# A change to a kernel

A Trainium2 kernel in raw Bass. Each change is traced through the code before it is run; then its result is given, and at the end why.

## The inputs

From the reference program:

~~~python
D_MODEL = 1024
BATCH = 1
SEQ = 256
DEPTH = 2
HEAD_DIM = 64
NA_HEADS = 8
DIFF_HEADS = 4
GQA_Q_HEADS = 8
GQA_KV_HEADS = 2
BRANCH_WIDTH = 512
N_BRANCHES = 3
D_FF = 2816
GRID_W = 64
NA_WIN_ROWS = 8
NA_WIN_COLS = 16
WINDOW = 128
BLOCK = 128
T5_BUCKETS = 32
T5_MAX_DIST = 128
T5_HEADS = DIFF_HEADS + GQA_Q_HEADS
NEG_INF = -1e30
EPS = 1e-6
PROJ_SPLITS = (
    NA_HEADS * HEAD_DIM, NA_HEADS * HEAD_DIM, NA_HEADS * HEAD_DIM,
    DIFF_HEADS * 2 * HEAD_DIM, DIFF_HEADS * 2 * HEAD_DIM, DIFF_HEADS * 2 * HEAD_DIM,
    GQA_Q_HEADS * HEAD_DIM, GQA_KV_HEADS * HEAD_DIM, GQA_KV_HEADS * HEAD_DIM,
)
W_IN_COLS = sum(PROJ_SPLITS)
PROJ_OFFSETS = tuple(sum(PROJ_SPLITS[:i + 1]) for i in range(len(PROJ_SPLITS) - 1))
DEPTH_2 = 1
CTX_LEN = 256
ATTN_HEADS = 8
ATTN_KV_HEADS = 2
GQA_GROUP = ATTN_HEADS // ATTN_KV_HEADS
RET_HEADS = 4
RET_QK_DIM = 64
RET_V_DIM = 128
ATTN_WIDTH = ATTN_HEADS * HEAD_DIM
RET_WIDTH = RET_HEADS * RET_V_DIM
PROJ_DIM = sum(PROJ_SIZES)
def setup_inputs(seed=0):
    out = dict(first_inputs(seed))
    for name, value in second_inputs(seed + 1).items():
        if name != "x":
            out[name + "_2"] = value
    return out
def setup_inputs(seed=0):
    import zlib
    import numpy as np
    out = dict(_drawn_inputs(seed))
    spreads = {}
    factors = {'b_gate': 8.0,
     'na_rpb': 3.671,
     'diff_subln_g': 3.543,
     'gqa_sink': 8.0,
     'b_ada_2': 5.007,
     'norm1_g_2': 3.627,
     'attn_q_norm_2': 8.0,
     'attn_k_norm_2': 8.0,
     'ret_gn_g_2': 5.542,
     'ret_gn_b_2': 8.0,
     'norm2_g_2': 3.077,
     'moe_b_grp_2': 8.0,
     'moe_b_exp_2': 7.673}
    for name, (base, spread) in spreads.items():
        noise = np.random.default_rng([zlib.crc32(name.encode()), seed]).standard_normal(out[name].shape)
        drawn = base * np.exp(spread * noise) if base else spread * noise
        out[name] = jnp.asarray(drawn.astype(out[name].dtype))
    for name, factor in factors.items():
        out[name] = (out[name] * factor).astype(out[name].dtype)
    return out
~~~

## The kernel

This version passes the check below. Parts that the changes do not touch are left out, as marked.

~~~python
import math
from contextlib import ExitStack
import numpy as np
import concourse.bass as bass
from concourse import mybir
ALU = mybir.AluOpType
ACT = mybir.ActivationFunctionType
F32 = mybir.dt.float32
FR = mybir.dt.float32r
U32 = mybir.dt.uint32
I32 = mybir.dt.int32
AX = mybir.AxisListType
P = 128
T = 256
TT = T // P
D = 1024
KD = D // P
DEPTH = 2
FF_BLOCKS = 2816 // 256
BR = 3
HD = 64
NA_H, DIFF_H, GQA_H = 8, 4, 8
# ... lines 23 to 29 stand in the diff
SLOTS = 64
QUAD = 4
BLOCKS = -(-((T * TOP_K + EXPERTS * (SLOTS - 1)) // SLOTS) // QUAD) * QUAD
# ... lines 33 to 37 left out
PIECE = 1024
LONG = 2 * PIECE
RING, RING_OVER, RING_RAW = 12, 7, RAW // 2
WORK = 4
CONST = {}
_at = 0
for _name, _n in (("ident", P), ("anti", P), ("na_mask", 64), ("rope_cos", T), ("rope_sin", T),
# ... lines 45 to 51 left out
VEC = {}
# ... lines 53 to 58 left out
def constants():
    c = np.zeros((P, CONST_N + 3 * P), np.float32)
    def put(name, a):
        at, n = CONST[name]
        c[:a.shape[0], at:at + n] = a
    put("ident", np.eye(P, dtype=np.float32))
    put("anti", np.eye(P, dtype=np.float32)[::-1])
# ... lines 66 to 68 left out
    put("na_mask", np.where((k >= start) & (k < start + 16), 0.0, NEG).astype(np.float32))
# ... lines 70 to 92 left out
    first = np.array([8, 12, 16, 23, 32, 46, 64, 91])
    large = 7 + np.sum(n[:, None] >= first[None], axis=1)
# ... lines 95 to 98 left out
    put("window", window)
    c[:, CONST_MOE:CONST_MOE + P] = np.arange(P)[:, None] < np.arange(P)[None]
    c[:, CONST_MOE + P:] = np.arange(2 * P)[None]
# ... lines 102 to 108 stand in the diff
        ADA_UNITS[_stage + (_b,)] = len(ADA_UNITS)
# ... lines 110 to 129 stand in the diff
        plan.extend([(kind, key, c, 0), (kind, key, c, 1)])
    def ffn(key):
        for b in range(FF_BLOCKS + 1):
            if b < FF_BLOCKS:
# ... lines 134 to 137 left out
    for l in range(DEPTH):
# ... lines 139 to 154 left out
        for kind in ("moe_gate", "moe_up", "moe_down"):
# ... lines 156 to 169 left out
    def step(self, k=1):
        self.n += k
        return self.n - 1
def build(nc, I, out):
    ctx = ExitStack()
    with ctx:
        def sb(name, shape, dt=F32):
            return ctx.enter_context(nc.sbuf_tensor(name, shape, dt))
        def ev(name):
            return ctx.enter_context(nc.semaphore(name))
# ... lines 180 to 182 left out
        W = sb("W", [P, RAW, PIECE])
        WH = sb("WH", [P, PAIRS, PIECE], FR)
        WL = sb("WL", [P, PAIRS, PIECE], FR)
# ... lines 186 to 232 left out
        def zone(*wanted):
            with ExitStack() as place_of:
                return [place_of.enter_context(nc.sbuf_tensor(*w)) for w in wanted]
        V, QK, yT, gT, Z, T5, S, PT, hh = zone(
# ... lines 237 to 248 stand in the diff
            place, slot, blocks, scan, first, ring_zone = zone(
            ("h2h", [P, TT, D], FR), ("h2l", [P, TT, D], FR), ("XT", [P, 2, KD, QUAD * SLOTS], F32),
            ("Sel", [P, TT, 2 * P], FR), ("Sel_a", [P, TT, 2 * P], F32), ("SelW", [P, 2, TT, P], F32),
            ("SelW_a", [P, TT, P], F32), ("SelT", [P, 2, T], F32),
            ("sgE", [P, 512], F32), ("hidE", [P, 512], F32), ("hidT", [P, HIDDEN, P], F32), ("yS", [P, D], F32),
            ("place", [P, TT, EXPERTS], F32), ("slot", [P, 3, TT, EXPERTS], F32), ("blocks", [P, EXPERTS], F32),
            ("scan", [P, 2, 2 * EXPERTS], F32), ("first", [P, EXPERTS], F32),
# ... lines 256 to 262 stand in the diff
        vrow = PT[:, 0, 0:256].rearrange("p (a n) -> p a n", a=2)
        padt = PT[:, 0, 256:384]
        lamrow = flat(T5[:, :, :])[:, 512:1024]
        lamprod = flat(T5[:, :, :])[:, 1024:1280]
        t5row = flat(T5[:, :, :])[0:12, 0:512]
        bucket = flat(T5[:, :, :])[0:32, 1280:1792]
# ... lines 269 to 271 left out
        VR = flat(T5[:, :, :])[:, 0:2048].rearrange("p (a n) -> p a n", a=4)
        VA = flat(V[:, :, :])[:, 0:512].rearrange("p (a n) -> p a n", a=4)
        raw = flat(Z[:, :, :]).rearrange("p (a n) -> p a n", a=6)
        WG = PT[:, 0, :].rearrange("p (k n) -> p k n", k=KD)
        tmpD = flat(mT[:, :, :])[:, 0:512]
        earlier, slot_no = moe_const[:, 0:P], moe_const[:, P:3 * P]
        def by_part(a, j):
            at = (j % 2) * 64
            return a[:, j // 2, :].rearrange("p (k m) -> p k m", k=KD)[:, :, at:at + 64]
        def const(name, rows=P):
            at, n = CONST[name]
            return C[0:rows, at:at + n]
        def col(name, k=0):
            return vec[:, VEC[name][0] + k:VEC[name][0] + k + 1]
        def cols(name):
            at, n = VEC[name]
            return vec[:, at:at + n]
# ... lines 289 to 294 stand in the diff
        loads = ev("setup_loads")
        xload = ev("x_load")
        cload = ev("ctx_load")
# ... lines 298 to 300 left out
        pair_used = ev("pair_used")
# ... lines 302 to 309 left out
        work_ready = ev("work_ready")
# ... lines 311 to 327 left out
        order = ev("dve_order")
        setup = ev("setup_ready")
        act_setup = ev("act_setup")
# ... lines 331 to 336 stand in the diff
        dpart = ev("decay_arg_ready")
        dexp = ev("decay_exp_ready")
# ... lines 339 to 371 left out
        moe_at = plan.index(("moe_gate", 0, 0, 0))
        rest_at = plan.index(("moe_gate", COMMON, 0, 0))
        def piece_place(i):
            if i < moe_at:
                return W[:, i % RAW, :], raw_loaded[i % RAW], 16 * (i // RAW + 1)
            n = (i - moe_at) % RING
            tile = ring_over[:, n, :] if n < RING_OVER else ring_zone[:, n - RING_OVER, :]
            return tile, ring_loaded[n], 16 * ((i - moe_at) // RING + 1)
# ... lines 380 to 386 left out
        def piece_source(kind, key, c, half):
            if kind == "ffn_down":
                w = I["ffn_w_down"][key[0], key[1]]
                at = (2 * c + half) * P
                return w[at:at + P, :].rearrange("(k p) n -> p k n", p=P)
# ... lines 392 to 395 left out
            elif kind in ("moe_gate", "moe_up"):
                w = I["moe_w_gate_2" if kind == "moe_gate" else "moe_w_up_2"][0, bass.ds(key, 1)]
                return w.rearrange("o (p k) n -> p (o k) n", k=KD)[:, 4 * c:4 * c + 4, :]
            elif kind == "moe_down":
                w = I["moe_w_down_2"][0, bass.ds(key, 1)]
# ... lines 401 to 406 left out
        def _(sp):
# ... lines 408 to 411 left out
            def spread(dst, src, n):
                row = bass.AP(tensor=src.tensor, offset=0, ap=[[0, P], [1, n]])
# ... lines 414 to 427 left out
            def load_ada(u):
                if ada_earlier(u) is not None:
                    sp.wait_ge(ada_used, ada_earlier(u) + 1)
                for l in range(DEPTH):
                    if u == min(a for (m, i, _), a in ADA_UNITS.items() if (m, i) == (l, 1)):
# ... lines 433 to 438 left out
            def first_experts(pieces):
                for n in pieces:
# ... lines 441 to 444 left out
                    if n < RING_RAW:
                        last = max(moe_at - RAW + (slot - moe_at) % RAW for slot in (2 * n, 2 * n + 1))
                        sp.wait_ge(plain_used, plain_no[last] + 1)
                    kind, e, c, half = plan[moe_at + n]
                    src = piece_source(kind, e, c, half)
                    tile, loaded, _ = piece_place(moe_at + n)
                    sp.dma_start(tile.rearrange("p (k n) -> p k n", k=src.shape[1]), src).then_inc(loaded, 16)
            def stream(first, last):
                expert = {}
                for i in range(first, last):
                    kind, key, c, half = plan[i]
                    if plan[i] == ("w_out2", 0, 2, 1):
                        first_experts(range(RING_RAW, RING_OVER))
                    if kind == "ffn_gate" and half == 0 and ada_unit(*key, c) is not None:
                        load_ada(ada_unit(*key, c))
                    back = i - (RING if i >= moe_at else RAW)
                    if back >= 0:
                        if back in split_no:
                            sp.wait_ge(low_ready, split_no[back] + 1)
                        else:
                            sp.wait_ge(plain_used, plain_no[back] + 1)
                    if kind == "moe_gate" and c == 0:
                        expert[key] = sp.value_load(expert_of[0:1, key:key + 1], min_val=0, max_val=EXPERTS - 1)
                    src = piece_source(kind, expert.get(key, key) if i >= moe_at else key, c, half)
                    tile, loaded, _ = piece_place(i)
                    sp.dma_start(tile.rearrange("p (k n) -> p k n", k=src.shape[1]), src).then_inc(loaded, 16)
                    if plan[i] == ("w_in2", 0, 0, 0):
                        sp.dma_start(moe_const[:, :], I["consts"][:, CONST_MOE:]).then_inc(moe_load, 16)
                        sp.wait_ge(m_ready, KD * DEPTH)
                        sp.dma_start(mod_scr.rearrange("(k p) -> p k", p=P), MOD[:, 24:32, 0], allow_slow_non_contiguous=True)\
                            .then_inc(shift_scr, 16)
                    if plan[i] == ("w_in2", 0, 5, 0):
                        sp.wait_ge(shift_scr, 16)
                        sp.dma_start(shift_of[:, :], mod_scr.rearrange("(p k) -> p k", k=KD)).then_inc(shift_load, 16)
                    if plan[i] == ("ffn_gate", (1, 1), 3, 0):
                        sp.dma_start(ctok, I["ctx_2"][0].rearrange("(a p) n -> p a n", p=P)).then_inc(cload, 16)
            def store_bias_rows():
                sp.wait_ge(pad_load, 16)
# ... lines 483 to 495 stand in the diff
            pads = padt[0:DEPTH * NA_H * NA_ROWS, 48:79]
# ... lines 497 to 509 stand in the diff
            stream(moe_at + RING, rest_at)
            with sp.If(sp.value_load(expert_of[0:1, 63:64], min_val=0, max_val=BLOCKS) > COMMON):
                stream(rest_at, len(plan))
# ... lines 513 to 522 left out
        def _(pe):
# ... lines 524 to 526 left out
            def mm(o, lhsT, rhs, start, stop, then=None, **kw):
                ins = nc.tensor.matmul(o, lhsT, rhs, start=start, stop=stop, skip_group_check=True, **kw)
                if then is not None:
                    ins.then_inc(then, 1)
                elif st["pairs"]:
                    ins.then_inc(pair_used, st["pairs"])
                    st["pairs"] = 0
                elif st["ada"]:
                    ins.then_inc(ada_used, st["ada"])
                    st["ada"] = 0
                elif st["plain"]:
                    ins.then_inc(plain_used, st["plain"])
                    st["plain"] = 0
                return ins
# ... lines 541 to 544 left out
            def begin():
                if turns.n >= WORK:
                    pe.wait_ge(work_free, turns.n - WORK + 1)
                return ps[:, turns.bank(), :]
            def dve_did(n):
                pe.wait_ge(work_free, n + 1)
            def take(kind):
                i = st["taken"]
                assert plan[i][0] == kind, (plan[i], kind)
                st["taken"] += 1
                if i in split_no:
                    n = split_no[i]
                    pe.wait_ge(low_ready, n + 1)
                    return split_place(n)[0:2]
                tile, loaded, count = piece_place(i)
                pe.wait_ge(loaded, count)
                return tile
# ... lines 562 to 565 left out
            def at(w, a, n=P):
# ... lines 567 to 570 left out
            def ada_rows(u):
                bank = begin()
# ... lines 573 to 580 left out
            def ada_columns(u):
                dve_did(ada_turn[u])
                bank = begin()
                for f in range(2):
                    mm(bank[:, 2 * f:2 * f + 2], ada_row[:, u % 2, f * P:(f + 1) * P], const("ada_sum"),
                       f == 0, f == 1, then=work_ready if f else None)
                turns.step()
            def squares_by_strip():
                for k in range(KD):
                    if k % 2 == 0:
                        pe.wait_ge(sq_ready, due(sq_ready))
                    at = k % 4 * 32
                    mm(ps[at:at + 32, 0, 0:T], ones[:, 0:32], mT[:, k, :], k < 4, k >= 4,
# ... lines 594 to 596 left out
                mm(ps[:, 1, 0:T], ones[:, :], rs[:, :], True, True, then=sum_ready)
            def turn_factor(l):
                pe.wait_ge(rstd_ready, 3 * l + 2)
# ... lines 600 to 619 stand in the diff
                    if k % 2 == 0:
                        pe.wait_ge(sq_ready, due(sq_ready))
                    mm(bank[:, 0:T], ones[:, :], mT[:, k, :], k == 0, k == KD - 1,
                       then=work_ready if k == KD - 1 else None)
                turns.step()
            def two_tiles(kind, bank, h_wait=False, then=None):
                for half in range(2):
                    w = take(kind)
                    for f in range(2):
                        for j in range(4):
# ... lines 630 to 632 left out
                            mm3(bank[:, f * T:(f + 1) * T], at(w, j * 256 + f * P), h_at(k),
                                half + f + j == 0, k == KD - 1, then=then if f and k == KD - 1 else None)
                    done_pair()
            def late_vectors():
                pe.wait_ge(loads, LOADED)
                bank = begin()
# ... lines 639 to 642 left out
                bank = begin()
                mm(bank[0:12, 0:512], table[:, :], bucket, True, True, then=work_ready)
                turns.step()
            def ffn(l, i):
                for b in range(FF_BLOCKS + 1):
                    if b < FF_BLOCKS:
                        two_tiles("ffn_gate", begin(), h_wait=b == 0, then=work_ready)
# ... lines 650 to 652 left out
                        two_tiles("ffn_up", begin(), then=work_ready)
# ... lines 654 to 658 left out
                    if ada_unit(l, i, b) is not None:
                        if ada_unit(l, i, b) == 0:
                            pe.wait_ge(act_setup, 3)
# ... lines 662 to 668 stand in the diff
                        for f in range(2):
                            w = take("ffn_down")
                            hid = at((hid_h[:, c % 2, :], hid_l[:, c % 2, :]), f * T, T)
                            for n in range(KD):
                                end = c == FF_BLOCKS - 1 and f == 1
                                mm3(ps[:, n // 2, (n % 2) * T:(n % 2 + 1) * T], at(w, n * P), hid,
# ... lines 675 to 678 left out
            bank = begin()
# ... lines 680 to 682 left out
            for b in range(4):
                bank = begin()
# ... lines 685 to 691 left out
            pe.wait_ge(setup, due(setup))
            for l in range(DEPTH):
                ffn(l, 0)
                proj = {}
                for c in range(15):
                    bank = begin()
                    if c not in (4, 5, 10, 11, 14):
                        two_tiles("w_in", bank, h_wait=c == 0, then=work_ready)
                    else:
                        for half in range(2):
                            w = take("w_in")
                            for j in range(4):
                                k = 4 * half + j
                                end = k == KD - 1
                                if c == 14:
                                    mm3(bank[:, 0:T], at(w, j * 256), h_at(k), k == 0, end)
                                n, v0 = (P, T) if c == 14 else (256, 0)
                                for tt in range(TT):
                                    mm3(bank[:, v0 + tt * n:v0 + (tt + 1) * n], h_at(k, tt * P, P),
                                        at(w, j * 256 + 256 - n, n), k == 0 and tt == 0 and c != 14, end,
# ... lines 712 to 722 left out
                for s in range(36):
                    if s < 24:
# ... lines 725 to 734 left out
                        bank = begin()
                        for q in range(TT):
                            mm(bank[:, q * T:(q + 1) * T], QK[base:base + 64, qt_, q * P:(q + 1) * P],
                               QK[base:base + 64, kt_, :], True, True, then=work_ready if q else None)
# ... lines 739 to 743 left out
                        for f in range(2):
                            for j in range(4):
                                last = i % 2 == 1 and j == 3
                                mm3(ps[:, m % 2, f * T:(f + 1) * T], at(w, j * 256 + f * P),
# ... lines 748 to 751 left out
                    if 0 <= j < 24:
# ... lines 753 to 760 left out
                        bank = begin()
# ... lines 762 to 768 left out
                    if 0 <= u < 24:
                        pe.wait_ge(p_ready, due(p_ready))
                        if u // 8 != 1 or u % 2 == 1:
                            bank = begin()
# ... lines 773 to 779 left out
                    if 0 <= u < 24 and (u // 8 != 1 or u % 2 == 1):
# ... lines 781 to 790 left out
                        bank = begin()
# ... lines 792 to 795 left out
                    if s == 18:
                        pe.wait_ge(sq_ready, due(sq_ready))
                        for j in range(2):
                            bank = begin()
                            mm(bank[:, 0:512], ones[:, :], QK[:, 2 * j:2 * j + 2, :], True, True, then=work_ready)
# ... lines 801 to 834 left out
            def product(ws, src, bank, g, got):
                for half, w in enumerate(ws):
                    for j in range(4):
# ... lines 838 to 841 left out
                        rows = [0, 1] if g not in (2, 3, 7, 8, 9, 10) else [0] if g in (2, 3) else []
# ... lines 843 to 884 left out
            for s in range(19):
                if s < 16:
# ... lines 887 to 889 left out
                    if s >= 2:
                        pe.wait_ge(exps, 24 * DEPTH + s - 1)
# ... lines 892 to 935 left out
            def logits_and_squares(b):
# ... lines 937 to 940 left out
                for k in (2 * b, 2 * b + 1):
                    at = k % 2 * 64
# ... lines 943 to 945 left out
                for k in (2 * b, 2 * b + 1):
                    at = k % 4 * 32
# ... lines 948 to 990 left out
            def gather(quad):
                pe.wait_ge(sel_ready, due(sel_ready))
                for g in range(4):
                    bank = begin()
                    for j in range(2):
                        k = 2 * g + j
                        for part in (h2h, h2l):
                            for tt in range(TT):
                                first, end = part is h2h and tt == 0, part is h2l and tt == 1
# ... lines 1000 to 1016 left out
            def hidden_product(kind, pair, x_idx=None):
                bank = begin()
                for j in range(2):
                    w = [take(kind) for e in range(2)]
                    for i in range(4):
                        k = 4 * j + i
                        for e in range(2):
                            if x_idx is not None and k % 2 + e == 0:
                                dve_did(x_idx - 3 + k // 2)
                            at = (pair % 2 * 2 + e) * SLOTS
# ... lines 1027 to 1037 left out
            def down_product():
                bank = [begin(), None]
                turns.step()
                bank[1] = begin()
                y_idx = turns.step()
                for j in range(2):
                    w = [take("moe_down") for e in range(2)]
                    for c in (2 * j, 2 * j + 1):
                        for half in range(2):
                            at = (c % 2) * D + half * 512
                            for e in range(2):
                                mm(bank[half][e * SLOTS:(e + 1) * SLOTS, :], hidT[:, c, e * SLOTS:(e + 1) * SLOTS],
                                   w[e][:, at:at + 512], c == 0, c == HIDDEN - 1,
# ... lines 1051 to 1053 left out
            def experts(first, last):
                x_idx = gather(first // QUAD)
                y_idx = None
                for pair in range(first // 2, last // 2):
# ... lines 1058 to 1065 left out
                    if pair == first // 2:
# ... lines 1067 to 1081 left out
            def last_squares(b):
                pe.wait_ge(last_x, b + 1)
                pe.wait_ge(sq_ready, due(sq_ready))
                for k in (2 * b, 2 * b + 1):
                    at = k % 4 * 32
                    mm(ps[at:at + 32, 0, 0:T], ones[:, 0:32], mT[:, k, :], k < 4, k >= 4,
# ... lines 1088 to 1107 left out
        def _(act):
# ... lines 1109 to 1114 left out
            def halves(free=0):
                while may_split(st["split"], st["used"], free):
# ... lines 1117 to 1119 left out
                    high, _, before = split_place(n)
# ... lines 1121 to 1142 left out
            def root():
                act.wait_ge(sum_ready, due(sum_ready))
                nc.scalar.activation(rs[:, :], ps[:, 1, 0:T], ACT.Sqrt, bias=eps[:, :], scale=1.0 / (32 * D))\
                    .then_inc(rms, 1)
            def norm(src, last=False, rs_free=0):
                for b in range(4):
                    act.wait_ge(x_tiles, due(x_tiles))
                    nc.scalar.activation(mT[:, 2 * b:2 * b + 2, :], src[:, 2 * b:2 * b + 2, :], ACT.Square).then_inc(sq_ready, 1)
# ... lines 1151 to 1157 left out
                nc.scalar.activation(rs[:, :], bank[:, 0:T], ACT.Sqrt, bias=eps[:, :], scale=1.0 / D).then_inc(rms, 1)
                turns.step()
            def set_up():
                act.wait_ge(setup, due(setup, 2))
# ... lines 1162 to 1164 left out
                nc.scalar.activation(lf[:, :], dect[:, :], ACT.Ln, bias=1.0).then_inc(act_setup, 1)
                nc.scalar.activation(sc_[:, :, 0], cols("c"), ACT.Silu)
                nc.scalar.activation(sc_[:, :, 1], cols("c_ctx"), ACT.Silu).then_inc(act_setup, 1)
            def ffn(l, i):
                for b in range(FF_BLOCKS):
# ... lines 1170 to 1179 left out
                    if b:
                        used(2)
                    turns.step()
# ... lines 1183 to 1198 stand in the diff
            rows(0, 56, 48, I["b_gate"].rearrange("l (k p) -> (l k) p", p=P))
            rows(0, 104, 2, I["diff_subln_g"])
            for half in range(2):
                act.dma_start(vrow[106:107, 0, half * 64:half * 64 + 64], I["attn_q_norm_2"]).then_inc(loads, 16)
                act.dma_start(vrow[107:108, 0, half * 64:half * 64 + 64], I["attn_k_norm_2"]).then_inc(loads, 16)
            rows(1, 0, 8, I["c_2"].rearrange("o (k p) -> (o k) p", p=P))
            rows(1, 8, 8, I["c_ctx_2"].rearrange("(k p) -> k p", p=P))
            rows(1, 16, 48, I["b_ada_2"].rearrange("o (k p) -> (o k) p", p=P))
            rows(1, 64, 8, I["norm1_g_2"].rearrange("o (k p) -> (o k) p", p=P))
            rows(1, 72, 8, I["norm2_g_2"].rearrange("o (k p) -> (o k) p", p=P))
            rows(1, 80, 8, I["final_norm_g_2"].rearrange("(k p) -> k p", p=P))
            rows(1, 88, 4, I["ret_gn_g_2"].rearrange("o (k p) -> (o k) p", p=P))
            rows(1, 92, 4, I["ret_gn_b_2"].rearrange("o (k p) -> (o k) p", p=P))
            turns.step(5)
            for l in range(DEPTH):
# ... lines 1214 to 1224 left out
                for s in range(36):
                    if s < 24:
# ... lines 1227 to 1230 left out
                        if s >= 16:
                            h = s - 16
                            for q in range(TT):
                                nc.scalar.activation(es[:, b, q:q + 1], sink[:, l * 8 + h:l * 8 + h + 1], ACT.Exp,
                                                     bias=nm[:, b, q:q + 1])
                        for q in range(TT):
                            ins = nc.scalar.activation(S[:, b, q * T:(q + 1) * T], S[:, b, q * T:(q + 1) * T], ACT.Exp,
                                                       bias=nm[:, b, q:q + 1], accum_out=sm[:, b, q:q + 1])
                        ins.then_inc(exps, 1)
                        if s % 2 == 1:
                            act.wait_ge(gate_scaled, due(gate_scaled))
                            for f in range(2):
                                t = s - 1 + f
                                g = gT[:, (t // 8 % 2) * 8 + t % 8, :]
                                ins = nc.scalar.activation(g, g, ACT.Tanh, bias=bgh[:, l * 24 + t:l * 24 + t + 1],
# ... lines 1246 to 1255 left out
                    if s == 18:
                        act.wait_ge(work_free, turns.n)
                        nc.scalar.activation(QK[:, 0:4, :], yT[:, 4:8, :], ACT.Square).then_inc(sq_ready, 1)
                        for j in range(2):
                            bank = look()
                            nc.scalar.activation(QK[:, 4 + 2 * j:6 + 2 * j, :], bank[:, 0:512], ACT.Sqrt,
                                                         bias=eps[:, :], scale=1.0 / P).then_inc(rms, 1)
# ... lines 1263 to 1269 stand in the diff
            turns.step()
            norm(xT)
            norm(cT, rs_free=turns.n)
# ... lines 1273 to 1279 left out
            def side(kind, piece):
                if kind == "ss":
                    n = 512 if piece in (0, 1) else 256
                    bank = look()
                    nc.scalar.activation(PT[:, piece % 2, 0:n], bank[:, 0:n], ACT.Sqrt, bias=eps[:, :],
# ... lines 1285 to 1299 left out
            def decay(h):
                ctxd, own = Dm[:, h, 0:2, :], Dm[:, h, 2:4, :]
                dist = const("distance").rearrange("p (a t) -> p a t", a=2)
                act.wait_ge(dpart, due(dpart))
                nc.scalar.activation(ctxd, dist, ACT.Exp, bias=lf256[:, h:h + 1], scale=lf[:, h:h + 1])
                nc.scalar.activation(tmpD.rearrange("p (a t) -> p a t", a=2), dist, ACT.Exp,
                                     bias=lf256[:, 4 + h:5 + h], scale=dect[:, 4 + h:5 + h])
                nc.scalar.activation(own, own, ACT.Exp).then_inc(dexp, 1)
            decay(0)
            for s in range(19):
                if s % 4 == 1 and s // 4 + 1 < 4:
                    decay(s // 4 + 1)
                if s < 16:
                    b = s % 4
                    act.wait_ge(smax, due(smax))
                    nc.scalar.activation(S[:, b, :], ps[:, 2 + s % 2, :], ACT.Exp, bias=nm[:, b, 0:1],
# ... lines 1316 to 1329 left out
            for j in range(2):
                bank = look()
                nc.scalar.activation(S[:, j, :], bank[:, 0:512], ACT.Sqrt, bias=eps[:, :], scale=1.0 / P).then_inc(rms, 1)
# ... lines 1333 to 1347 left out
            nc.scalar.activation(rstd_of[:, :], ps[:, 1, 0:TT], ACT.Sqrt, bias=eps[:, :],
# ... lines 1349 to 1358 left out
            def experts(first, last):
                turns.step(4)
                for pair in range(first // 2, last // 2):
# ... lines 1362 to 1365 left out
                    turns.step(pair == first // 2)
# ... lines 1367 to 1383 left out
            nc.scalar.activation(rstd_of[:, :], ps[:, 1, 0:TT], ACT.Sqrt, bias=eps[:, :], scale=1.0 / (32 * D))\
# ... lines 1385 to 1391 left out
        def _(dve):
# ... lines 1393 to 1396 left out
            def take():
                dve.wait_ge(work_ready, turns.n + 1)
                return ps[:, turns.bank(), :]
            def give(ins):
                ins.then_inc(work_free, 1)
                return turns.step()
            def given():
                dve.wait_ge(work_free, turns.n)
            def link(ins):
                ins.then_inc(order, 1)
                dve.wait_ge(order, due(order))
            def rests(free=0):
                while may_split(st["split"], st["used"], free):
# ... lines 1410 to 1412 left out
                    high, low, _ = split_place(n)
# ... lines 1414 to 1422 left out
            def update(b, scale):
                dve.wait_ge(acc_ready, due(acc_ready))
                x2 = flat(xT[:, 2 * b:2 * b + 2, :])
# ... lines 1426 to 1448 left out
            def factor_by_two():
                return rstd[:, :].rearrange("p (a t) -> p a t", a=1).to_broadcast([P, 2, T])
            def norm(src, dst, gain, shift=None, pairs=False, last=False):
# ... lines 1452 to 1460 left out
                for k in range(KD):
                    ins = v.scalar_tensor_tensor(out=dst[:, k, :], in0=src[:, k, :], scalar=gain(k), in1=rstd[:, :],
# ... lines 1463 to 1472 left out
            def residual(scale, waited=False):
                if not waited:
                    dve.wait_ge(acc_ready, due(acc_ready))
                for b in range(4):
                    x2 = flat(xT[:, 2 * b:2 * b + 2, :])
# ... lines 1478 to 1490 left out
            def ada_columns(u):
                bank = take()
                bias = cols("b_ada")[:, 2 * u:2 * u + 2].rearrange("p (a n) -> p a n", n=1).to_broadcast([P, 2, 2])
                give(v.tensor_tensor(MOD[:, 2 * u:2 * u + 2, :], bank[:, 0:4].rearrange("p (a n) -> p a n", n=2),
                                     bias, ALU.add))
            def late_vectors():
# ... lines 1497 to 1500 left out
                for l in range(DEPTH):
# ... lines 1502 to 1512 left out
                for l in range(DEPTH):
# ... lines 1514 to 1518 left out
                v.tensor_scalar(dec[:, :], dec[:, :], 0.0, None, ALU.min).then_inc(setup, 1)
            def late_factors():
# ... lines 1521 to 1524 left out
                for l in range(DEPTH):
                    link(v.tensor_tensor(neglam[:, l:l + 1], lamt[:, 4 + 2 * l + 1:4 + 2 * l + 2],
# ... lines 1527 to 1541 stand in the diff
                    if b == 0:
                        used(2)
                        norm_factor()
# ... lines 1545 to 1558 left out
                    if (l, i, b) == (0, 0, LATE_BLOCK + 2):
                        late_factors()
                    if ada_unit(l, i, b) is not None:
# ... lines 1562 to 1568 stand in the diff
                    ada_columns(ada_unit(l, i, FF_BLOCKS - 1))
                used(2)
            v.memset(ones[:, :], 1.0).then_inc(setup, 1)
# ... lines 1572 to 1579 left out
            for b in range(4):
                bank = take()
                give(v.tensor_copy(flat(xT[:, 2 * b:2 * b + 2, :]), bank))
                given()
                v.tensor_copy(rt[:, 0, b:b + 1], eps[:, :]).then_inc(x_tiles, 1)
            for k in range(KD):
                low(k, lambda k: col("norm_g", k))
            rests(free=2)
# ... lines 1588 to 1594 stand in the diff
                        used(2)
                        norm_factor()
                    bank = take()
# ... lines 1598 to 1600 left out
                    if c in (4, 5, 10, 11):
                        at = (c - 4) * 256 if c < 6 else 512 + (c - 10) * 256
                        for tt in range(TT):
                            ins = v.tensor_scalar(V[:, tt, at:at + 256], bank[:, tt * 256:(tt + 1) * 256],
                                                  rstd_of[:, tt:tt + 1], None, ALU.mult)
                        give(ins)
                    elif c == 14:
                        v.tensor_tensor(QK[:, 20, :], bank[:, 0:T], rstd[:, :], ALU.mult)
                        v.tensor_tensor(QK[0:64, 21, :], bank[64:128, 0:T], rstd[0:64, :], ALU.mult)
                        v.tensor_tensor(QK[64:128, 21, :], bank[0:64, 0:T], rstd[64:128, :], ALU.mult)
# ... lines 1611 to 1614 left out
                    else:
                        tile = {0: 0, 1: 2, 2: 4, 3: 6, 6: 8, 7: 10, 8: 12, 9: 14, 12: 16, 13: 18}[c]
                        scale = HD ** -0.5 if c in (0, 1, 6, 7, 12, 13) else 1.0
                        give(v.scalar_tensor_tensor(out=QK[:, tile:tile + 2, :], in0=by_two(bank), scalar=scale,
                                                    in1=factor_by_two(), op0=ALU.mult, op1=ALU.mult))
                for s in range(36):
                    if s < 24:
                        branch, i, b = s // 8, s % 8, s % 4
                        bank = take()
                        table_b = Z[:, i, :] if branch == 0 else T5[:, i // 2 if branch == 1 else 4 + i, :]
# ... lines 1625 to 1663 left out
                    if s == 18:
                        for j in range(2):
                            take()
                            dve.wait_ge(rms, due(rms))
                            r2 = flat(QK[:, 4 + 2 * j:6 + 2 * j, :])
                            give(v.reciprocal(r2, r2))
                            given()
                            for h in (2 * j, 2 * j + 1):
                                v.scalar_tensor_tensor(
                                    out=yT[:, 4 + h, :], in0=yT[:, 4 + h, :], scalar=subg[:, l:l + 1],
                                    in1=QK[:, 4 + h, :], op0=ALU.mult, op1=ALU.mult).then_inc(yn_ready, 1)
                    if s < 24:
# ... lines 1676 to 1698 left out
                        if s % 2 == 1:
                            dve.wait_ge(gate_ready, due(gate_ready))
                            g = flat(gT[:, (branch % 2) * 8 + i - 1:(branch % 2) * 8 + i + 1, :])
# ... lines 1702 to 1704 left out
                if l + 1 < DEPTH:
# ... lines 1706 to 1709 left out
            def scaled(src, dst):
# ... lines 1711 to 1714 left out
                factor = rstd[:, :].rearrange("p (a t) -> p a t", a=1).to_broadcast([P, KD, T])
                return v.tensor_tensor(dst, src, factor, ALU.mult)
            norm(xT, xT, lambda k: col("final_g", k), pairs=True)
            for b in range(4):
                bank = take()
                give(v.tensor_copy(flat(cT[:, 2 * b:2 * b + 2, :]), bank))
# ... lines 1721 to 1736 left out
            def both(dst, swapped, src):
                v.tensor_copy(QK[0:64, swapped, :], src[64:128])
                return v.tensor_copy(QK[64:128, swapped, :], src[0:64])
# ... lines 1740 to 1772 left out
            for g in range(13):
# ... lines 1774 to 1784 left out
                elif g <= 10:
                    a = 2 if g in (7, 9) else 0
                    at = 0 if g in (7, 8) else 256
# ... lines 1788 to 1843 left out
            for j in range(2):
                v.tensor_copy(flat(mT[:, 2 * j:2 * j + 2, :]), ps[:, j, :]).then_inc(gn_ready, 1)
# ... lines 1846 to 1850 left out
            for j in range(2):
# ... lines 1852 to 1860 left out
                for h in (2 * j, 2 * j + 1):
                    v.tensor_tensor(yT[:, 4 + h, :], mT[:, h, :], QK[:, 14 + h, :], ALU.mult).then_inc(m_ready, 1)
# ... lines 1863 to 2096 left out
        def _(pool):
# ... lines 2098 to 2118 left out
~~~

## The check

Each version is built for the chip and then run in the instruction-level simulator with its race detector on. The run must end, and the outputs must be finite and agree with the reference within bounds. A version can fail by a data race, a semaphore race, a deadlock, NaN or inf, wrong values, a read of memory that it has not written, or a refusal by the build. The simulator fills memory that was never written with NaN and refuses most reads of bytes that still belong to an earlier tile. The race detector takes semaphore waits and drains, with what follows from them, as order. Queue order serves between TensorE's matmuls and transposes, except in the row-tile case below; on another engine it does not order a compute instruction's write after an earlier compute instruction's read, whatever the distance. It also counts as data races, when nothing orders them, two engines on one PSUM bank and 32-partition quadrant, reads included; two matmuls from different row tiles of one tiling mode into one bank and quadrant; and two Pool instructions in which different Q7 cores both read or both write the same 16 partitions, the cores being counted from each operand's start partition. A wait on an engine's compute instruction covers its earlier compute instructions. Most reads of SBUF or PSUM bytes last written under another tensor's name are refused, padding included.

## Change 1, to the kernel above

~~~diff
--- before.py
+++ after.py
@@ -23,7 +23,7 @@
 NEG = -1e30
 EPS = 1e-6
 NA_ROWS = 7
-NA_RUN = 5 * P + 64
+NA_ROW = NA_ROWS * P
 EXPERTS, GROUPS, PER_GROUP = 32, 4, 8
 TOP_K = 2
 HIDDEN = 512 // P
@@ -102,7 +102,6 @@
     return c
 ADA_BLOCKS = (((0, 0), (4, 6, 8, 10)), ((0, 1), (1, 2, 4, 5, 7, 8, 10)), ((1, 0), (1, 2, 4, 5, 7, 8, 10)),
               ((1, 1), (1, 3, 4, 6, 7, 9)))
-ADA_ALONE = 4
 ADA_UNITS = {}
 for _stage, _blocks in ADA_BLOCKS:
     for _b in _blocks:
@@ -110,20 +109,15 @@
 def ada_unit(l, i, b):
     return ADA_UNITS.get((l, i, b))
 def ada_buffer(u):
-    return 0 if u < ADA_ALONE else u % 2
+    return u % 2
 def ada_loads(u):
     return sum(ada_buffer(a) == ada_buffer(u) for a in range(u + 1))
 def ada_earlier(u):
     same = [a for a in range(u) if ada_buffer(a) == ada_buffer(u)]
     return same[-1] if same else None
 LATE_BLOCK, LATE_TURNS = 1, 2
-STORE_AT, T5_AT, NA_AT = 20, 23, (28, 33)
-def bias_tables(l, i, b):
-    if i or not 3 <= b < FF_BLOCKS:
-        return []
-    tables = [("t5", h) for h in range(12)] + [("na", h) for h in range(NA_H)]
-    at = 3 * (b - 3)
-    return [t for t in tables[at:at + 3] if l == 0 or t[0] == "na"]
+STORE_AT, REPEAT_AT, T5_AT, NA_AT = 20, (36, 42), 50, 56
+NA_SHIFTS = 64
 def stream_plan():
     plan = []
     def add(kind, key, c):
@@ -237,12 +231,9 @@
             ("V", [P, TT, 1152], F32), ("QK", [P, 22, T], F32), ("yT", [P, 12, T], F32), ("gT", [P, 16, T], F32),
             ("Z", [P, NA_H, 6 * 64], F32), ("T5", [P, 12, 3 * P], F32), ("S", [P, 4, 2 * T], F32),
             ("PT", [P, 2, 2 * T], F32), ("hh", [P, KD, T], FR))
-        _, R5, ada_a = zone(("V_and_QK", [P, TT * 1152 + 22 * T], F32), ("R5", [P, 12, 3 * P], F32),
-                            ("ada_a", [P, 2, PIECE], F32))
-        ada_b = zone(("up_to_ada_b", [P, TT * 1152 + 22 * T + 12 * 3 * P - 2 * PIECE], F32),
-                     ("ada_b", [P, 2, PIECE], F32))[1]
+        _, ada_a, ada_b = zone(("V_and_QK", [P, TT * 1152 + 22 * T], F32), ("ada_a", [P, 2, PIECE], F32),
+                               ("ada_b", [P, 2, PIECE], F32))
         ada_w = (ada_a, ada_b)
-        R5 = R5[:, :, :]
         hid_h, hid_l = zone(("hid_h", [P, 2, 2 * T], FR), ("hid_l", [P, 2, 2 * T], FR))
         hT = zone(("gap", [P, ZONE // 4], F32), ("hT", [P, KD, T], F32))[1]
         h2h, h2l, XT, Sel, Sel_a, SelW, SelW_a, SelT, sgE, hidE, hidT, yS, \
@@ -256,7 +247,6 @@
             ("ring_zone", [P, RING - RING_OVER, LONG], F32))
         flat = lambda a: a.rearrange("p a b -> p (a b)")
         sg, hid_f = S[:, 0:2, :], S[:, 2:4, :]
-        R = flat(QK[:, :, :]).rearrange("p (h n) -> p h n", h=NA_H)
         xtok = flat(mT[:, :, :]).rearrange("p (a n) -> p a n", a=TT)
         ctok = flat(yT[:, 0:8, :]).rearrange("p (a n) -> p a n", a=TT)
         otok = flat(mT[:, :, :]).rearrange("p (a n) -> p a n", a=TT)
@@ -289,6 +279,16 @@
         ident, anti = const("ident"), const("anti")
         na_scr = nc.dram_tensor("na_scr", (DEPTH * NA_H * NA_ROWS, P), F32, kind="Internal").ap()
         t5_scr = nc.dram_tensor("t5_scr", (12, 512), F32, kind="Internal").ap()
+        na_rep = nc.dram_tensor("na_rep", (DEPTH * NA_H, NA_SHIFTS, NA_ROW), F32, kind="Internal").ap()
+        t5_rep = nc.dram_tensor("t5_rep", (12, P, 512), F32, kind="Internal").ap()
+        def load_na(queue, l):
+            for half in range(2):
+                first = l * NA_H * NA_SHIFTS * NA_ROW + (1 - half) * P + NA_SHIFTS - 1
+                for h in range(NA_H):
+                    src = bass.AP(tensor=na_rep.tensor, offset=first + h * NA_SHIFTS * NA_ROW,
+                                  ap=[[NA_ROW - 1, NA_SHIFTS], [P, 6], [1, 64]])
+                    queue.dma_start(Z[half * 64:half * 64 + 64, h, :].rearrange("p (a n) -> p a n", a=6), src)\
+                        .then_inc(r_load, 16)
         mod_scr = nc.dram_tensor("mod_scr", (D,), F32, kind="Internal").ap()
         LOADED = 16 * 27
         first_loads = ev("first_loads")
@@ -331,6 +331,7 @@
         pad_ready = ev("pad_ready")
         pad_load = ev("pad_load")
         scr = ev("scratch_written")
+        repeated = ev("scratch_repeated")
         r_load = ev("shifted_load")
         t5_load = ev("t5_shifted_load")
         t5r = ev("t5_rows_ready")
@@ -483,13 +484,13 @@
                 sp.dma_start(na_scr, padt[0:DEPTH * NA_H * NA_ROWS, :]).then_inc(scr, 16)
                 sp.wait_ge(t5r, due(t5r))
                 sp.dma_start(t5_scr, t5row).then_inc(scr, 16)
+            def repeat_rows(scratch, rows, n):
+                return bass.AP(tensor=scratch.tensor, offset=0, ap=[[n, rows.shape[0]], [0, rows.shape[1]], [1, n]])
             def load_t5():
-                sp.wait_ge(scr, due(scr, 32))
-                src = bass.AP(tensor=t5_scr.tensor, offset=0, ap=[[1, P], [512, 12], [1, 3 * P]])
-                sp.dma_start(R5, src).then_inc(t5_load, 16)
-            def load_na(half):
-                src = bass.AP(tensor=na_scr.tensor, offset=half * P, ap=[[1, 64], [NA_ROWS * P, NA_H], [1, NA_RUN]])
-                sp.dma_start(R[half * 64:half * 64 + 64, :, :], src).then_inc(r_load, 16)
+                sp.wait_ge(repeated, 32)
+                sp.wait_ge(setup, 2)
+                src = bass.AP(tensor=t5_rep.tensor, offset=P - 1, ap=[[511, P], [P * 512, 12], [1, 3 * P]])
+                sp.dma_start(T5[:, :, :], src).then_inc(t5_load, 16)
             stream(0, RAW)
             later_loads()
             sp.wait_ge(pad_ready, due(pad_ready))
@@ -497,13 +498,16 @@
             sp.dma_start(pads, I["na_rpb"][:, :, 4:11, :]).then_inc(pad_load, 16)
             stream(RAW, STORE_AT)
             store_bias_rows()
-            stream(STORE_AT, T5_AT)
+            stream(STORE_AT, REPEAT_AT[0])
+            sp.wait_ge(scr, due(scr, 32))
+            sp.dma_start(t5_rep, repeat_rows(t5_scr, t5_rep, 512)).then_inc(repeated, 16)
+            stream(REPEAT_AT[0], REPEAT_AT[1])
+            sp.dma_start(na_rep, repeat_rows(na_scr, na_rep, NA_ROW)).then_inc(repeated, 16)
+            stream(REPEAT_AT[1], T5_AT)
             load_t5()
-            stream(T5_AT, NA_AT[0])
-            load_na(0)
-            stream(NA_AT[0], NA_AT[1])
-            load_na(1)
-            stream(NA_AT[1], moe_at)
+            stream(T5_AT, NA_AT)
+            load_na(sp, 0)
+            stream(NA_AT, moe_at)
             first_experts(range(RING_OVER, RING))
             first_experts(range(RING_RAW))
             sp.wait_ge(table_ready, 1)
@@ -600,20 +604,6 @@
                 for tt in range(TT):
                     mm(ps[:, 0, tt:tt + 1], rstd[0:1, tt * P:(tt + 1) * P], ones[0:1, 0:1], tt == 0, tt == 1,
                        then=turned_ready if tt else None)
-            def bias(l, i, b):
-                for kind, h in bias_tables(l, i, b):
-                    if h == 0 and kind == "t5":
-                        pe.wait_ge(t5_load, 16)
-                    if h == 0 and kind == "na":
-                        pe.wait_ge(r_load, 32 * (l + 1))
-                    bank = begin()
-                    if kind == "t5":
-                        mm(bank[:, 0:384], anti, R5[:, h, :], True, True, then=work_ready)
-                    else:
-                        src = R[:, h, 0:640].rearrange("p (a n) -> p a n", n=P)[:, :, 0:64]
-                        mm(bank[:, 0:320], anti, src, True, True)
-                        mm(bank[:, 320:384], anti, R[:, h, 640:704], True, True, then=work_ready)
-                    turns.step()
             def norm():
                 bank = begin()
                 for k in range(KD):
@@ -662,7 +652,6 @@
                         ada_rows(ada_unit(l, i, b))
                     if ada_unit(l, i, b - 1) is not None:
                         ada_columns(ada_unit(l, i, b - 1))
-                    bias(l, i, b)
                     if b:
                         c = b - 1
                         pe.wait_ge(hid_ready, due(hid_ready))
@@ -1183,16 +1172,10 @@
                     if (l, i, b) == (0, 0, LATE_BLOCK):
                         turns.step(LATE_TURNS)
                     turns.step((ada_unit(l, i, b) is not None) + (ada_unit(l, i, b - 1) is not None))
-                    turns.step(len(bias_tables(l, i, b)))
                     if b:
                         used(2)
                 turns.step(ada_unit(l, i, FF_BLOCKS - 1) is not None)
                 used(2)
-            def load_na_bias(l):
-                for half in range(2):
-                    first = (l * NA_H * NA_ROWS + half) * P
-                    src = bass.AP(tensor=na_scr.tensor, offset=first, ap=[[1, 64], [NA_ROWS * P, NA_H], [1, NA_RUN]])
-                    act.dma_start(R[half * 64:half * 64 + 64, :, :], src).then_inc(r_load, 16)
             def rows(tile, at, n, src):
                 act.dma_start(vrow[at:at + n, tile, :], src).then_inc(loads, 16)
             rows(0, 48, 8, I["final_g"].rearrange("(k p) -> k p", p=P))
@@ -1263,7 +1246,7 @@
                             turns.step()
                 round_and_square(lambda k: col("norm_g", l * 24 + 16 + k), ahead=True)
                 if l + 1 < DEPTH:
-                    load_na_bias(l + 1)
+                    load_na(act, l + 1)
                 ffn(l, 1)
             norm(xT)
             turns.step(4)
@@ -1527,15 +1510,12 @@
                                          lamt[:, 4 + 2 * l:4 + 2 * l + 1], ALU.subtract))
                     link(v.tensor_tensor(neglam[:, l:l + 1], neglam[:, l:l + 1], const("lam_init")[:, l:l + 1],
                                          ALU.subtract))
-            def bias(l, i, b):
-                for kind, h in bias_tables(l, i, b):
-                    bank = take()
-                    if kind == "t5":
-                        give(v.tensor_copy(T5[:, h, :], bank[:, 0:384]))
-                    else:
-                        mask = const("na_mask").rearrange("p (a n) -> p a n", a=1).to_broadcast([P, 6, 64])
-                        give(v.tensor_tensor(Z[:, h, :].rearrange("p (a n) -> p a n", a=6),
-                                             bank[:, 0:384].rearrange("p (a n) -> p a n", a=6), mask, ALU.add))
+            def mask_columns(l, h):
+                if h == 0:
+                    dve.wait_ge(r_load, 16 * 2 * NA_H * (l + 1))
+                mask = const("na_mask").rearrange("p (a n) -> p a n", a=1).to_broadcast([P, 6, 64])
+                z = Z[:, h, :].rearrange("p (a n) -> p a n", a=6)
+                return v.tensor_tensor(z, z, mask, ALU.add)
             def ffn(l, i):
                 for b in range(FF_BLOCKS):
                     used(2)
@@ -1562,7 +1542,6 @@
                         ada_rows(ada_unit(l, i, b))
                     if ada_unit(l, i, b - 1) is not None:
                         ada_columns(ada_unit(l, i, b - 1))
-                    bias(l, i, b)
                     if b:
                         used(2)
                 if ada_unit(l, i, FF_BLOCKS - 1) is not None:
@@ -1588,7 +1567,11 @@
             for l in range(DEPTH):
                 ffn(l, 0)
                 update_and_split(0.5, lambda k: col("norm_g", l * 24 + 8 + k))
+                if l == 0:
+                    dve.wait_ge(t5_load, 16)
                 for c in range(15):
+                    if 2 <= c < 2 + NA_H:
+                        link(mask_columns(l, c - 2))
                     if c != 1:
                         used(2)
                     if c == 0:
~~~

### Trace

1. Hunks in the diff's order.
- `NA_RUN` becomes `NA_ROW = NA_ROWS * P` = 896.
- `ADA_ALONE` goes, so `ada_buffer(u)` is `u % 2` for every unit. `bias_tables` goes. `REPEAT_AT` and `NA_SHIFTS` appear, and `T5_AT` and `NA_AT` get new values.
- Zone: `R5` goes. `ada_a` and `ada_b` now lie directly behind V and QK. The view `R` goes.
- New DRAM scratch `na_rep` (16, 64, 896) and `t5_rep` (12, 128, 512), with `load_na` writing Z and raising `r_load`.
- New semaphore `repeated`.
- SP: `repeat_rows`, `load_t5` writing T5, and new stream cut points 36, 42, 50 and 56.
- PE, ACT and DVE: `bias` and its turns are removed. ACT calls `load_na(act, l + 1)`. DVE gains `mask_columns` and a wait on `t5_load`.

2. Do the NA addresses give the old table? The old Z[p] was R[127-p] through `anti`. For p = 0 that is R row 127, half 1, p' = 63, source column 128 + 63 + 128a + n. The new half 0, q = 0 starts at (1-0)*128 + 63 = 191, the same. For q = 63 the step of 895 gives row 63, column 191 - 63 = 128, the old p = 63 value. Half 1, q = 0 starts at 63, and the old p = 64 read R row 63 of half 0, column 63. The largest column is 191 + 640 + 63 = 894, below 896. The 64 shifts fit.

3. Do the T5 addresses agree? Offset 127 with step 511 is row q, column 127 - q. At q = 127 the column is 0; at q = 0 the last is 127 + 383 = 510, inside 512. The old value was R5[127-p], column 127 - p + n. Equal. The head step P*512 = 65536 matches `t5_rep`.

4. Are the repeats complete before they are read? `repeat_rows` covers 16 x 64 x 896 and 12 x 128 x 512 with source step 0 on the middle dim; a DMA source may repeat. SP waits `scr` 32 before the first repeat. Each repeat adds 16 to `repeated`, and `sp.wait_ge(repeated, 32)` in `load_t5` needs the full total of both. `load_na(sp, 0)` follows on SP. For layer 1, ACT runs after DVE work that follows `dve.wait_ge(t5_load, 16)`, and T5's load was issued after `sp.wait_ge(repeated, 32)`. Ordered.

5. Do the counts of `r_load` hold? Each layer has 2 x 8 DMAs of 16, or 256. `mask_columns` waits 16*2*8*(l+1): 256, then 512. Layer 1's DMAs are issued only after the layer 0 attention, which follows the first wait, so no mixing. The Z masks run at c = 2..9 for h = 0..7, each through `link`, so the later table reads on DVE have their wait.

6. Can the T5 load hit setup data? `t5row` is stored before `scr` reaches 32. `bucket` is read by PE before `t5r`. The lambda scratch belongs to `late_vectors`, whose last printed instruction gives `setup`; SP waits `setup` 2. Some `late_vectors` and `late_factors` lines are left out, so this is closed only as far as printed. No wait in a circle appears: `setup` comes from block 1, piece 50 is well past it.

7. Do the removed turns balance? PE, ACT and DVE each lose the same `bias` turns. ACT's `turns.step(len(...))` goes with them. `work_ready` and `work_free` stay paired.

8. Where do the ada buffers lie now? In floats behind V_and_QK: yT takes 12*256 = 0..3072, gT 3072..7168. Before, `ada_b` was at 4608 - 2048 = 2560..4608 and `ada_a` at 4608..6656. Now `ada_a` is 0..2048 and `ada_b` 2048..4096. Who else uses 0..2048 while units are loaded? `ctok = flat(yT[:, 0:8, :])` is exactly 8*256 = 2048 floats at 0..2048. The old buffers began at 2560 and missed it; the new `ada_a` covers it whole.

9. Do the lifetimes meet? Units: stages hold 4, 7, 7 and 6 blocks, so stage (1, 1) has u = 18..23 at blocks 1, 3, 4, 6, 7, 9. Even units 18, 20, 22 use `ada_a`. SP trips:
- ffn_gate block 1: `load_ada(18)` into 0..2048.
- block 3: `load_ada(19)` into `ada_b`, waiting `ada_used` for unit 17. After the piece, `if plan[i] == ("ffn_gate", (1, 1), 3, 0)` issues `sp.dma_start(ctok, ...)`, raising `cload`, into the same 0..2048.
- block 4: `load_ada(20)`. `ada_earlier(20)` = 18, so it waits `ada_used` 19, then loads `ada_a`.
- block 7: `load_ada(22)` again writes `ada_a`.
The weight-load line itself is left out, but `ada_w = (ada_a, ada_b)` indexed by the buffer is its only printed purpose.

10. Does anything order the ctok DMA before load 20? `ada_used` counts PE reads of units, and the piece waits count weight slots; neither depends on `cload`. The printed special wait in `load_ada` fires only at the smallest unit of a stage, which is 18 here. The Trainium skill's page on DMA engines states that two DMAs through one engine or queue are not ordered, and only a completion semaphore orders them. So two DMA writes to the same yT bytes stand unordered.

11. Is ctok possibly dead by then? DVE copies the transposed context into cT after `norm(xT, xT, ... "final_g" ...)`, behind both ffn stages of layer 1, and ACT and PE turns follow that order. ctok must live through blocks 4 and 7. Even if the race went unseen, the context would be read as yT from bytes last written as `ada_a`. That second fault comes later.

12. Other effects of the move: in stages (0, 1) and (1, 1) the first unit's wait guards yT and gT against attention, and those lines are left out. The ctok DMA might also overtake PE's read of unit 18, since block 3 waits only for unit 17; whether the weight-slot waits cover it depends on RAW, left out. Neither is needed for the finding.

13. Weighing: the table addressing, `repeated`, `r_load` and turn counts close. The fault is the placement of `ada_a` on `ctok`. On every schedule load 20 is issued with no wait on the ctok DMA, so the overlap is met in ffn (1, 1), before the read of ctok or any wrong value could be seen. The forecast is a data race.

Verdict before the run: it fails with a data race (chance of passing: 5 in 100).

### Result

The version failed with a data race.

~~~text
RaceCondition: Single-core race (core 0)
WRITE(yT) without proper synchronization with prior op READ(ada_a) which is PE instruction #8503, but this WRITE is only synchronized with PE instructions through #8479. The current op is SDMA packets on HWDGE queue of SP (qSPDynamicHW) engines 0,1,2,3,4,5,6,7,8,9,10,11,12,13,14,15 (#440 on engine 0).
Prior Instruction I-11666 :  PE Matmult wait:S[ada_loaded0]>=320 out=[dt.float32@ps_set+3584:[[4096, 32], [1, 256]]] in=[dt.float32@ada_a_set:[[2048, 128], [1, 256]], dt.float32@sc__set:[[256, 128], [1, 32]]] start_tensor_calc=True stop_tensor_calc=False tile_size=(128, 32) tile_position=(0, 0)  update:S[pair_used]++1
Current Instruction I-875 :  SP DMACopy out=[dt.float32@yT_set:[[3072, 128], [1024, 2], [1, 1024]]] in=[dt.float32@in_ctx_2_dram_set:[[1024, 128], [131072, 2], [1, 1024]]] queue=qSPDynamicHW mode=Copy oob_is_err=True cce_op=AluOpType.bypass single_packet=False ant_dge_precooked=True  update:S[ctx_load]+=16
~~~

## Trying a fix

Step 8 found the overlap; step 12 named this pair. The `yT` write is the `ctok` DMA raising `ctx_load`; PE #8503 reads unit 18 from `ada_a` (320 = 10 even units of 32). It is synchronized only through #8479. Disjoint bytes also cure step 10's race with load 20.

~~~diff
--- before.py
+++ after.py
@@ -232,6 +232,6 @@
             ("Z", [P, NA_H, 6 * 64], F32), ("T5", [P, 12, 3 * P], F32), ("S", [P, 4, 2 * T], F32),
             ("PT", [P, 2, 2 * T], F32), ("hh", [P, KD, T], FR))
-        _, ada_a, ada_b = zone(("V_and_QK", [P, TT * 1152 + 22 * T], F32), ("ada_a", [P, 2, PIECE], F32),
-                               ("ada_b", [P, 2, PIECE], F32))
+        _, ada_b, ada_a = zone(("up_to_ada_b", [P, TT * 1152 + 22 * T + 2 * PIECE], F32),
+                               ("ada_b", [P, 2, PIECE], F32), ("ada_a", [P, 2, PIECE], F32))
         ada_w = (ada_a, ada_b)
         hid_h, hid_l = zone(("hid_h", [P, 2, 2 * T], FR), ("hid_l", [P, 2, 2 * T], FR))
~~~

`ctok` keeps floats 0..2048 behind V and QK. `ada_b` stays at 2048..4096, and `ada_a` moves to 4096..6144, below the end of `gT` at 7168, so `Z` and `T5` stay clear. Counts do not change. The risk is an attention access to `gT` that the left-out wait at a stage's first unit misses; the old buffers spanned 2560..6656, so it likely covers these bytes. A later hidden fault remains possible. Chance of passing: 87 in 100.

The patched version passed the check.

The run confirms that the moved buffers clear `ctok` and that the later reads pass; the patched version was not run on a chip. The patch cures the fault by placement, adds no wait and keeps the direct table loads. The forecast's "so it likely covers these bytes" guesses at a left-out wait, and the old span 2560..6656 does not hold all of 2048..6144: floats 2048..2560 lie outside it.

## Why change 1 failed

The deciding rule comes from the message and the code: a DMA write needs waits or drains that order it after an engine's earlier read of the same bytes, whichever tensor name the reader used. Before the change placement alone protected these lines: `ada_b` at 2560..4608 and `ada_a` at 4608..6656 lay clear of `ctok`. The Trainium skill's overview says engines run in parallel and are ordered only by semaphores, so on a chip context data could replace ada weights before the matmul reads them.

The trace in hindsight. Step 8 decided it: the new `ada_a` covers `ctok` whole, and step 9 shows that `ctok` is loaded while the ada units still run.

Step 13 rests the forecast on a later pair: "On every schedule load 20 is issued with no wait on the ctok DMA, so the overlap is met". The reported pair is earlier, and step 12 had it: the `ctok` write against PE's read of unit 18. Step 12 left it open, "depends on RAW, left out", and added "Neither is needed for the finding". The message settles that the waits do not cover that read.

The write pair with load 20 and step 11's read of overwritten context were never reached. The patched version has neither overlap. Step 6 rests partly on left-out lines; the patched version keeps that `load_t5` and shows no fault there.

To carry over. When a zone buffer moves, compare its new float range with every view over the same bytes, such as `ctok` on yT. For each write there, check that it is ordered after the last reads and writes of those bytes under the other name, and not only after an earlier unit's use of the double buffer. Check too that it does not land on data that is still to be read. Where either check fails, place the buffers apart; where only the first fails, adding the missing wait serves too.
